# Gated short convolution and dilated ALiBi attention layer with RMS norms

A Trainium2 kernel in Tile, and a series of changes to it. Each change is traced through the code, then its result is given.

The kernel normalises `x`, transposes it, splits it into float32r high and low parts, and forms the input projections other than V, which takes plain products, with a seven-product block scheme in `sec`, storing the results in DRAM tiles. The three dilated windows become one softmax per head: `tab` carries the distance and minus the log of how many windows hold each key, `scores` writes negated logits with a running minimum and their exponentials into `pr` tiles, and `values` transposes them on TensorE and multiplies by V. `divide` and `spread` normalise a pair of heads and store it in `o_dram`, while `conv_out` runs the convolution output projection between and after the heads. The last part merges both branches into `mhi` and `mlo`, multiplies by `w_o`, adds `x` and normalises again. SBUF pools are stacked from a left and a right side, tiles of one tag share a fixed number of slots, and tracked accesses to SBUF, PSUM and DRAM tiles order the engines and DMAs.

## The reference

~~~python
import math
import jax, jax.numpy as jnp
from jax import lax
import numpy as np
D_MODEL = 1024
BATCH = 1
SEQ = 1024
DEPTH = 1
D_CONV = D_MODEL
CONV_WIDTH = 3
N_HEADS = 16
HEAD_DIM = 64
D_ATTN = N_HEADS * HEAD_DIM
ATTN_PATTERNS = ((128, 1), (512, 4), (2048, 16))
QB = 128
IN_COLS = 4 * D_CONV + 4 * D_ATTN + 2 * D_MODEL
EPS = 1e-6
kernel_name = "hybrid_gated_shortconv_dilated_alibi_attn"
def rms_norm(x, g):
    xf = x.astype(jnp.float32)
    y = xf * lax.rsqrt(jnp.mean(xf * xf, axis=-1, keepdims=True) + EPS)
    return (y * g.astype(jnp.float32)).astype(x.dtype)
def alibi_slopes(n_heads):
    return jnp.exp2(-8.0 * jnp.arange(1, n_heads + 1, dtype=jnp.float32) / n_heads)
def causal_depthwise_conv(u, w):
    return lax.conv_general_dilated(
        u, w.astype(u.dtype)[:, None, :], window_strides=(1,),
        padding=[(CONV_WIDTH - 1, 0)],
        dimension_numbers=("NWC", "WIO", "NWC"),
        feature_group_count=u.shape[-1])
def dilated_window_attention(q, k, v, window, dilation, slopes):
    B, S, H, Dh = q.shape
    d = dilation
    win = window // dilation
    assert win == QB
    L = S // d
    nb = -(-L // QB)
    Lp = nb * QB
    def to_sub(t):
        t = t.reshape(B, L, d, H, Dh)
        return jnp.pad(t, ((0, 0), (0, Lp - L), (0, 0), (0, 0), (0, 0)))
    qs = (to_sub(q) * (Dh ** -0.5)).reshape(B, nb, QB, d, H, Dh)
    def key_blocks(t):
        tp = jnp.pad(to_sub(t), ((0, 0), (QB, 0), (0, 0), (0, 0), (0, 0)))
        prev = tp[:, :Lp].reshape(B, nb, QB, d, H, Dh)
        cur = tp[:, QB:QB + Lp].reshape(B, nb, QB, d, H, Dh)
        return jnp.concatenate([prev, cur], axis=2)
    kb = key_blocks(k)
    vb = key_blocks(v)
    s = jnp.einsum("bnqrhe,bnkrhe->bnrhqk", qs, kb,
                   preferred_element_type=jnp.float32)
    q_loc = jnp.arange(QB)[:, None] + QB
    k_loc = jnp.arange(2 * QB)[None, :]
    delta = q_loc - k_loc
    key_sub = jnp.arange(nb)[:, None] * QB - QB + jnp.arange(2 * QB)[None, :]
    valid = ((delta >= 0) & (delta <= win))[None] & (key_sub >= 0)[:, None, :]
    bias = -slopes[:, None, None] * (d * delta).astype(jnp.float32)[None]
    s = jnp.where(valid[None, :, None, None], s + bias, -jnp.inf)
    m = jnp.max(s, axis=-1, keepdims=True)
    p = jnp.exp(s - m)
    den = jnp.sum(p, axis=-1)
    lse = m[..., 0] + jnp.log(den)
    o = jnp.einsum("bnrhqk,bnkrhe->bnqrhe", p, vb.astype(jnp.float32))
    o = o / jnp.transpose(den, (0, 1, 4, 2, 3))[..., None]
    o = o.reshape(B, Lp, d, H, Dh)[:, :L].reshape(B, S, H, Dh)
    lse = jnp.transpose(lse, (0, 1, 4, 2, 3)).reshape(B, Lp, d, H)[:, :L].reshape(B, S, H)
    return o, lse
def mixture_of_dilations(q, k, v, slopes):
    outs, lses = [], []
    for window, dilation in ATTN_PATTERNS:
        o, lse = dilated_window_attention(q, k, v, window, dilation, slopes)
        outs.append(o)
        lses.append(lse)
    alpha = jax.nn.softmax(jnp.stack(lses, axis=0), axis=0)
    o = jnp.sum(alpha[..., None] * jnp.stack(outs, axis=0), axis=0)
    return o.astype(q.dtype)
def hybrid_mixer(h, w_in, b_merge, conv_w, w_out_conv, w_out_attn, w_o):
    B, S, _ = h.shape
    proj = jnp.einsum("bsd,dc->bsc", h, w_in)
    splits = np.cumsum([D_CONV] * 4 + [D_ATTN] * 4 + [D_MODEL])
    xc, bg, cg, zc, q, k, v, za, g_conv, g_attn = jnp.split(proj, splits, axis=-1)
    c = causal_depthwise_conv(cg * xc, conv_w)
    y_conv = jnp.einsum("bsc,cd->bsd", jax.nn.silu(zc) * bg * c, w_out_conv)
    shp = (B, S, N_HEADS, HEAD_DIM)
    o = mixture_of_dilations(q.reshape(shp), k.reshape(shp), v.reshape(shp),
                             alibi_slopes(N_HEADS)).reshape(B, S, D_ATTN)
    y_attn = jnp.einsum("bsc,cd->bsd", jax.nn.silu(za) * o, w_out_attn)
    g_conv = jax.nn.sigmoid(g_conv + b_merge[:D_MODEL])
    g_attn = jax.nn.sigmoid(g_attn + b_merge[D_MODEL:])
    merged = g_conv * y_conv + g_attn * y_attn
    return jnp.einsum("bsd,de->bse", merged, w_o)
def setup_inputs(seed: int = 0) -> dict:
    key = jax.random.key(seed)
    ks = jax.random.split(key, 10)
    f32 = jnp.float32
    x = jax.random.normal(ks[0], (BATCH, SEQ, D_MODEL), f32)
    norm_g = 1.0 + 0.02 * jax.random.normal(ks[1], (DEPTH, D_MODEL), f32)
    w_in = jax.random.normal(ks[2], (DEPTH, D_MODEL, IN_COLS), f32) * D_MODEL ** -0.5
    b_merge = 0.01 * jax.random.normal(ks[3], (DEPTH, 2 * D_MODEL), f32)
    conv_w = jax.random.normal(ks[4], (DEPTH, CONV_WIDTH, D_CONV), f32) * CONV_WIDTH ** -0.5
    w_out_conv = jax.random.normal(ks[5], (DEPTH, D_CONV, D_MODEL), f32) * D_CONV ** -0.5
    w_out_attn = jax.random.normal(ks[6], (DEPTH, D_ATTN, D_MODEL), f32) * D_ATTN ** -0.5
    w_o = jax.random.normal(ks[7], (DEPTH, D_MODEL, D_MODEL), f32) * D_MODEL ** -0.5
    final_g = 1.0 + 0.02 * jax.random.normal(ks[8], (D_MODEL,), f32)
    return {"x": x, "norm_g": norm_g, "w_in": w_in, "b_merge": b_merge,
            "conv_w": conv_w, "w_out_conv": w_out_conv, "w_out_attn": w_out_attn,
            "w_o": w_o, "final_g": final_g}
def reference(x, norm_g, w_in, b_merge, conv_w, w_out_conv, w_out_attn, w_o, final_g):
    h = x
    for layer in range(DEPTH):
        u = rms_norm(h, norm_g[layer])
        h = h + hybrid_mixer(u, w_in[layer], b_merge[layer], conv_w[layer],
                             w_out_conv[layer], w_out_attn[layer], w_o[layer])
    return rms_norm(h, final_g)
_drawn_inputs = setup_inputs
def setup_inputs(seed=0):
    import zlib
    import numpy as np
    out = dict(_drawn_inputs(seed))
    spreads = {}
    factors = {'norm_g': 3.994, 'b_merge': 29.547, 'final_g': 8.952}
    for name, (base, spread) in spreads.items():
        noise = np.random.default_rng([zlib.crc32(name.encode()), seed]).standard_normal(out[name].shape)
        drawn = base * np.exp(spread * noise) if base else spread * noise
        out[name] = __import__('jax').numpy.asarray(drawn.astype(out[name].dtype))
    for name, factor in factors.items():
        out[name] = (out[name] * factor).astype(out[name].dtype)
    return out
~~~

## The kernel

This version passes the check below.

~~~python
import math
from contextlib import ExitStack
import numpy as np
import concourse.bass as bass
import concourse.tile as tile
from concourse import mybir
from concourse.masks import make_identity
from concourse._compat import with_exitstack
F32 = mybir.dt.float32
F32R = mybir.dt.float32r
AF = mybir.ActivationFunctionType
OP = mybir.AluOpType
PSUM = bass.MemoryType.PSUM
DRAM = bass.MemoryType.DRAM
P = 128
S = 1024
D = 1024
NK = D // P
NH = 16
HD = 64
NP = NH // 2
NB = S // P
EPS = 1e-6
BIG = 1e30
SLOPES = [float(np.exp2(np.float32(-8.0 * (i + 1) / NH))) for i in range(NH)]
def f(ap):
    return ap.bitcast(F32)
@with_exitstack
def layer(ctx, tc, x, norm_g, w_blk, w_v, b_merge, conv_w, w_conv, w_attn, w_o, final_g, tab, sel_in, out):
    nc = tc.nc
    ctx.enter_context(nc.allow_low_precision("float32 operands are split exactly into float32r pairs"))
    const = ctx.enter_context(tc.tile_pool(name="const", bufs=1, reuse_waits="tile"))
    wr = ctx.enter_context(tc.tile_pool(name="wr", bufs=4, reuse_waits="tile"))
    small = ctx.enter_context(tc.tile_pool(name="small", bufs=4, reuse_waits="tile"))
    dram = ctx.enter_context(tc.tile_pool(name="dram", bufs=1, space=DRAM))
    ps = ctx.enter_context(tc.tile_pool(name="ps", bufs=1, space=PSUM))
    ident = const.tile([P, P], F32, name="ident")
    make_identity(nc, ident)
    bm = const.tile([P, 16], F32, name="bm")
    nc.gpsimd.dma_start(bm, b_merge)
    cw = const.tile([P, NK, 3], F32, name="cw")
    nc.gpsimd.dma_start(cw, conv_w)
    v_dram = dram.tile([NP, P, NB * 256], F32, name="v_dram")
    o_dram = dram.tile([NP, P, S], F32, name="o_dram")
    m_dram = dram.tile([NK, P, S], F32, name="m_dram")
    r_dram = dram.tile([NP, 32, P], F32, name="r_dram")
    z_dram = dram.tile([NK, P, S], F32, name="z_dram")
    y_dram = dram.tile([2, NK, P, S], F32, name="y_dram")
    g_dram = dram.tile([2, NK, P, S], F32, name="g_dram")
    qk_dram = dram.tile([NP, 4, P, S], F32, name="qk_dram")
    turn = {}
    def bank(first=0, n=8):
        i = turn[first, n] = (turn.get((first, n), -1) + 1) % n
        return ps.tile([P, 512], F32, tag=f"bank{first + i}", name="bank")
    def split(hi, lo, src, eng=None):
        nc.scalar.copy(hi, src)
        (eng or nc.vector).tensor_sub(lo, src, f(hi))
    def load_w(src, eng=None):
        raw = wr.tile([P, NK, P], F32, tag="raw", name="raw")
        nc.sync.dma_start(raw, src)
        hi = wp.tile([P, NK, P], F32R, name="w_hi")
        lo = wp.tile([P, NK, P], F32R, name="w_lo")
        split(hi, lo, raw, eng)
        return hi, lo
    def mm3(pt, w, m, h):
        whi, wlo = w
        t = slice(h * 512, h * 512 + 512)
        for k, (mhi, mlo) in enumerate(m):
            nc.tensor.matmul(pt, whi[:, k, :], mhi[:, t], start=(k == 0), stop=False)
            nc.tensor.matmul(pt, whi[:, k, :], mlo[:, t], start=False, stop=False)
            nc.tensor.matmul(pt, wlo[:, k, :], mhi[:, t], start=False, stop=(k == NK - 1))
    def rstd_of(ss, y):
        a = small.tile([P, 1], F32, name="rs_a")
        nc.vector.tensor_scalar(a, ss, 1.0 / D, EPS, op0=OP.mult, op1=OP.add)
        r = small.tile([P, 1], F32, name="rs_r")
        nc.scalar.activation(r, a, AF.Sqrt)
        y0 = small.tile([P, 1], F32, name="rs_y")
        nc.vector.reciprocal(y0, r)
        t = small.tile([P, 1], F32, name="rs_t")
        nc.vector.scalar_tensor_tensor(t, y0, y0, a, op0=OP.mult, op1=OP.mult)
        nc.vector.tensor_scalar(y, t, -3.0, y0, op0=OP.add, op1=OP.mult)
    u_cm = tc.tile_pool(name="upool", bufs=1, side="right", reuse_waits="tile")
    upool = u_cm.__enter__()
    H = NK // 2
    def pair_of(pool, name):
        return (pool.tile([P, H, 512], F32R, name=f"{name}_hi", bufs=1), pool.tile([P, H, 512], F32R, name=f"{name}_lo", bufs=1))
    ub = {n: pair_of(upool, n) for n in ("b11", "b21", "b22", "t1", "t2", "t3", "t4")}
    with tc.tile_pool(name="p0", bufs=2, reuse_waits="tile") as p0:
        ub["b12"] = pair_of(p0, "b12")
        gb = p0.tile([P, D], F32, name="gb", bufs=1)
        xt = {}
        def load_x(i):
            xt[i] = p0.tile([P, D], F32, name="xt", bufs=3)
            nc.sync.dma_start(xt[i], x[i * P:(i + 1) * P, :])
        wv = {}
        def load_v(c):
            wv[c] = []
            raw = [wr.tile([P, H, 256], F32, name="raw") for _ in range(2)]
            for j in range(2):
                nc.sync.dma_start(raw[j], w_v[c, :, H * j:H * j + H, :])
            for j in range(2):
                hi = p0.tile([P, H, 256], F32R, name="v_hi", bufs=3)
                lo = p0.tile([P, H, 256], F32R, name="v_lo", bufs=3)
                split(hi, lo, raw[j], nc.gpsimd)
                wv[c].append((hi, lo))
        load_x(0)
        nc.sync.dma_start(gb, norm_g.to_broadcast([P, D]))
        nc.vector.tensor_scalar(gb, gb, -0.5, None, op0=OP.mult)
        load_v(0)
        load_x(1)
        def quads(t):
            n = "1" if t < 4 else "2"
            return ub["b1" + n], ub["b2" + n], slice((t % 4) * P, (t % 4 + 1) * P)
        for t in range(NB):
            if t + 2 < NB:
                load_x(t + 2)
            sq = p0.tile([P, D], mybir.dt.bfloat16, name="sq", bufs=1)
            ss = small.tile([P, 1], F32, name="ss")
            nc.scalar.activation(sq, xt[t], AF.Square, accum_out=ss)
            rs = small.tile([P, 1], F32, name="rs")
            rstd_of(ss, rs)
            xs = xt[t]
            nc.vector.scalar_tensor_tensor(xs, xt[t], rs, gb, op0=OP.mult, op1=OP.mult)
            tt = quads(t)[2]
            for g, qd in enumerate(quads(t)[:2]):
                pt = bank(0, 5).rearrange("p (k q) -> p k q", k=4)
                for k in range(4):
                    nc.tensor.transpose(pt[:, k, :], xs[:, (4 * g + k) * P:(4 * g + k + 1) * P], ident)
                split(qd[0][:, :, tt], qd[1][:, :, tt], pt)
        def halves(tile_):
            return tile_[:, :D // 2], tile_[:, D // 2:]
        def sums():
            for j in range(4):
                q = {n: [f(x[:, :, j * P:(j + 1) * P]) for x in ub[n]] for n in ("b11", "b12", "b21", "b22")}
                last = None
                for n in ("t1", "t2", "t3", "t4"):
                    d, e = (v.rearrange("p (k q) -> p k q", k=H) for v in halves(p0.tile([P, D], F32, tag="xt", name="tsum", bufs=3)))
                    if n == "t1":
                        nc.vector.tensor_sub(d, q["b12"][0], q["b11"][0])
                        nc.vector.tensor_sub(e, q["b12"][1], q["b11"][1])
                        nc.vector.tensor_add(d, d, e)
                    elif n == "t3":
                        nc.vector.tensor_sub(d, last, q["b11"][0])
                        nc.vector.tensor_sub(d, d, q["b11"][1])
                    else:
                        b = q["b22" if n == "t2" else "b21"]
                        nc.vector.tensor_sub(d, b[0], last)
                        nc.vector.tensor_add(d, d, b[1])
                    if n in ("t1", "t2"):
                        last = d
                    split(ub[n][0][:, :, j * P:(j + 1) * P], ub[n][1][:, :, j * P:(j + 1) * P], d, nc.gpsimd)
        for c in range(4):
            if c:
                load_v(c)
            for t in range(NB):
                q1, q2_, tt = quads(t)
                pv = bank(5, 3)[:, :256]
                for k in range(NK):
                    mhi, mlo = (q1, q2_)[k // H]
                    hi, lo = wv[c][k // H]
                    kk = k % H
                    nc.tensor.matmul(pv, mhi[:, kk, tt], hi[:, kk, :], start=(k == 0), stop=False)
                    nc.tensor.matmul(pv, mhi[:, kk, tt], lo[:, kk, :], start=False, stop=False)
                    nc.tensor.matmul(pv, mlo[:, kk, tt], hi[:, kk, :], start=False, stop=(k == NK - 1))
                v2 = p0.tile([P, 4, 2, HD], F32R, name="v2")
                split(v2[:, :, 0, :], v2[:, :, 1, :], pv.rearrange("p (h d) -> p h d", h=4))
                nc.sync.dma_start(
                    v_dram[2 * c:2 * c + 2, :, t * 256:(t + 1) * 256].rearrange("n p e -> p n e"),
                    f(v2).rearrange("p (n a) s d -> p n (a s d)", n=2))
        sums()
    T1, T2 = slice(0, 512), slice(512, 1024)
    pa_cm = tc.tile_pool(name="pa", bufs=2, side="right", reuse_waits="tile")
    pa = pa_cm.__enter__()
    pc_cm = tc.tile_pool(name="pc", bufs=1, reuse_waits="tile")
    pc = pc_cm.__enter__()
    def sec(c1, c2):
        raw = [wr.tile([P, NK, P], F32, name="raw") for _ in range(2)]
        for r, c in zip(raw, (c1, c2)):
            nc.sync.dma_start(r, w_blk[c])
        a11, a12, a21, a22 = raw[0][:, :H], raw[0][:, H:], raw[1][:, :H], raw[1][:, H:]
        sm = {n: pa.tile([P, H, P], F32, name=n, bufs=1) for n in ("s1", "s2", "s3", "s4")}
        nc.vector.tensor_add(sm["s1"], a21, a22)
        nc.vector.tensor_sub(sm["s2"], sm["s1"], a11)
        nc.vector.tensor_sub(sm["s3"], a11, a21)
        nc.vector.tensor_sub(sm["s4"], a12, sm["s2"])
        def prod(a, b):
            hi = pa.tile([P, H, P], F32R, name="a_hi", bufs=3)
            lo = pa.tile([P, H, P], F32R, name="a_lo", bufs=3)
            split(hi, lo, a)
            mhi, mlo = ub[b]
            pt = bank()
            for k in range(H):
                nc.tensor.matmul(pt, hi[:, k], mhi[:, k], start=k == 0, stop=False)
                nc.tensor.matmul(pt, hi[:, k], mlo[:, k], start=False, stop=False)
                nc.tensor.matmul(pt, lo[:, k], mhi[:, k], start=False, stop=k == H - 1)
            return pt
        def keep(name, a, b):
            v = pa.tile([P, 512], F32, name=name)
            nc.scalar.copy(v, prod(a, b))
            return v
        def added(a, b, v):
            pt = prod(a, b)
            o = pa.tile([P, 512], F32, name="sec_o", bufs=3)
            nc.vector.tensor_add(o, pt, v)
            return o
        x1 = keep("x1", a11, "b11")
        yield 0, T1, added(a12, "b21", x1)
        x5 = keep("x5", sm["s1"], "t1")
        x7 = keep("x7", sm["s3"], "t3")
        u2 = added(sm["s2"], "t2", x1)
        nc.vector.tensor_add(x7, x7, u2)
        nc.vector.tensor_add(u2, u2, x5)
        nc.vector.tensor_add(x5, x7, x5)
        yield 1, T2, x5
        yield 1, T1, added(a22, "t4", x7)
        yield 0, T2, added(sm["s4"], "b22", u2)
    def out_tile():
        return pa.tile([P, 512], F32, name="sg")
    for p in range(0, NP, 2):
        for s_ in range(2):
            for i, t, v in sec(32 + 8 * s_ + p, 33 + 8 * s_ + p):
                hi = pc.tile([P, 512], F32R, name="qk_hi", bufs=1)
                lo = pc.tile([P, 512], F32R, name="qk_lo", bufs=1)
                if s_ == 0:
                    nc.scalar.mul(hi, v, -0.125)
                    nc.vector.scalar_tensor_tensor(lo, v, -0.125, f(hi), op0=OP.mult, op1=OP.subtract)
                else:
                    split(hi, lo, v)
                nc.sync.dma_start(qk_dram[p + i, 2 * s_, :, t], f(hi))
                nc.sync.dma_start(qk_dram[p + i, 2 * s_ + 1, :, t], f(lo))
    for c in range(0, NK, 2):
        xc = pc.tile([P, 2, S], F32, name="xc", bufs=1)
        uu = pc.tile([P, 2, 2 + S], F32, name="uu", bufs=1)
        nc.gpsimd.memset(uu[:, :, 0:2], 0.0)
        for i, t, v in sec(c, c + 1):
            nc.scalar.copy(xc[:, i, t], v)
        for i, t, v in sec(16 + c, 17 + c):
            nc.vector.tensor_mul(uu[:, i, 2 + t.start:2 + t.stop], v, xc[:, i, t])
        cv = xc
        for i in range(2):
            w3 = cw[:, c + i]
            nc.scalar.mul(cv[:, i], uu[:, i, 2:2 + S], w3[:, 2:3])
            for j in (1, 0):
                nc.vector.scalar_tensor_tensor(cv[:, i], uu[:, i, j:j + S], w3[:, j:j + 1], cv[:, i], op0=OP.mult, op1=OP.add)
        for i, t, v in sec(8 + c, 9 + c):
            nc.vector.tensor_mul(cv[:, i, t], v, cv[:, i, t])
        for i, t, v in sec(24 + c, 25 + c):
            sg = out_tile()
            nc.scalar.activation(sg, v, AF.Sigmoid)
            nc.vector.tensor_mul(sg, v, sg)
            nc.vector.tensor_mul(sg, sg, cv[:, i, t])
            hi = pc.tile([P, 512], F32R, name="qk_hi", bufs=1)
            lo = pc.tile([P, 512], F32R, name="qk_lo", bufs=1)
            split(hi, lo, sg, nc.gpsimd)
            nc.sync.dma_start(y_dram[0, c + i, :, t], f(hi))
            nc.sync.dma_start(y_dram[1, c + i, :, t], f(lo))
    pc_cm.__exit__(None, None, None)
    at0 = ctx.enter_context(ExitStack())
    ap0 = at0.enter_context(tc.tile_pool(name="at0", bufs=1, reuse_waits="tile"))
    tb = ap0.tile([P, 2, S], F32, name="tb")
    nc.sync.dma_start(tb, tab)
    q2, kh, kl, bias = {}, {}, {}, {}
    def load_qk(hd, pool):
        p, a = divmod(hd, 2)
        n = slice(64 * a, 64 * a + 64)
        for dst, name, src in ((q2, "q2", (0, 1)), (kh, "kh", (2, 2)), (kl, "kl", (3, 3))):
            d = dst[hd] = pool.tile([P, S], F32R, name=name, bufs=1)
            for j in range(2):
                nc.sync.dma_start(f(d[64 * j:64 * j + 64]), qk_dram[p, src[j], n, :])
        bias[hd] = ap0.tile([P, S], F32, name="bias", bufs=2)
        if hd == 0:
            nc.vector.scalar_tensor_tensor(bias[hd], tb[:, 0, :], SLOPES[hd], tb[:, 1, :], op0=OP.mult, op1=OP.add)
        else:
            nc.gpsimd.tensor_scalar(bias[hd], tb[:, 0, :], SLOPES[hd], None, op0=OP.mult)
            nc.gpsimd.tensor_add(bias[hd], bias[hd], tb[:, 1, :])
    load_qk(0, ap0)
    for c in range(0, NK, 2):
        for i, t, v in sec(48 + c, 49 + c):
            sg = out_tile()
            nc.scalar.activation(sg, v, AF.Sigmoid)
            nc.vector.tensor_mul(sg, v, sg)
            nc.sync.dma_start(z_dram[c + i, :, t], sg)
    for s_ in range(2):
        for c in range(0, NK, 2):
            for i, t, v in sec(56 + 8 * s_ + c, 57 + 8 * s_ + c):
                sg = out_tile()
                b = 8 * s_ + c + i
                nc.scalar.activation(sg, v, AF.Sigmoid, bias=bm[:, b:b + 1])
                nc.sync.dma_start(g_dram[s_, c + i, :, t], sg)
    pa_cm.__exit__(None, None, None)
    u_cm.__exit__(None, None, None)
    wp = ctx.enter_context(tc.tile_pool(name="wp", bufs=2, side="right", reuse_waits="tile"))
    y_cm = tc.tile_pool(name="yp", bufs=1, side="right", reuse_waits="tile")
    yp = y_cm.__enter__()
    ghi = yp.tile([P, NK, S], F32R, name="ghi")
    glo = yp.tile([P, NK, S], F32R, name="glo")
    wk_cm = tc.tile_pool(name="wkb", bufs=1, side="right", reuse_waits="tile")
    work = wk_cm.__enter__()
    wc = {}
    def conv_out(c, h, pool, banks=(7, 1)):
        if h == 0:
            gc = wr.tile([P, S], F32, tag="raw", name="raw")
            nc.sync.dma_start(gc, g_dram[0, c])
            wc[c] = load_w(w_conv[c], nc.gpsimd), gc
        w, gc = wc[c]
        t = slice(h * 512, h * 512 + 512)
        py = bank(*banks)
        mm3(py, w, [(ghi[:, k], glo[:, k]) for k in range(NK)], h)
        sg = pool.tile([P, 512], F32, tag="otmp", name="sg", bufs=1 if pool is not work else 3)
        nc.vector.tensor_mul(sg, py, gc[:, t])
        nc.sync.dma_start(m_dram[c, :, t], sg)
    ap1 = at0.enter_context(tc.tile_pool(name="at1", bufs=1, reuse_waits="tile"))
    am = {}
    def load_act(c, hi, lo):
        nc.sync.dma_start(f(hi), z_dram[c])
        nc.sync.dma_start(f(lo), o_dram[c])
        for h in range(2):
            t = slice(h * 512, h * 512 + 512)
            act = work.tile([P, 512], F32, tag="otmp", name="act", bufs=3)
            nc.vector.tensor_mul(act, f(hi[:, t]), f(lo[:, t]))
            split(hi[:, t], lo[:, t], act)
        am[c] = hi, lo
    def act_tiles(*where):
        return [pool.tile([P, S], F32R, tag=tag, name=f"a_{tag}", bufs=bufs) for pool, tag, bufs in where]
    with tc.tile_pool(name="at", bufs=2, reuse_waits="tile") as at:
        diag = [at.tile([P, 2, 2, 256], F32R, name=f"diag{i}", bufs=1) for i in range(2)]
        for dg in diag:
            for s_ in range(2):
                nc.gpsimd.memset(f(dg[:, s_, 1, 0:P]), 0.0)
        vp, den = {}, {}
        sel = at.tile([4, P], F32R, name="sel", bufs=1)
        sel_raw = at.tile([4, P], F32, name="sel_raw", bufs=1)
        nc.gpsimd.dma_start(sel_raw, sel_in)
        nc.scalar.copy(sel, sel_raw)
        def load_head(hd):
            p, a = divmod(hd, 2)
            if hd:
                load_qk(hd, ap1 if a else ap0)
            vp[hd] = at.tile([P, NB, P], F32R, name="vp")
            nc.sync.dma_start(f(vp[hd]), v_dram[p].rearrange("p (b a c) -> p a b c", b=NB, a=2)[:, a])
            if a == 0:
                den[p] = at.tile([P, 2, NB], F32, name="den")
        CH = {1: [256], 2: [256], 3: [384], 4: [512], 5: [384, 256], 6: [512, 256], 7: [512, 384], 8: [512, 512]}
        nd = [0]
        ot = {}
        def scores(hd, bp):
            p, a = divmod(hd, 2)
            rows = {}
            for b in (bp, bp + 1):
                nk = (b + 1) * P
                rows[b] = pr = (ap0 if b < 4 else at).tile([P, nk], F32, name=f"pr{b}", bufs=1)
                nm = None
                c0 = 0
                for n in CH[b + 1]:
                    sc = bank(0, 2)
                    qs = q2[hd][:, b * P:(b + 1) * P]
                    nc.tensor.matmul(sc[:, :n], qs, kh[hd][:, c0:c0 + n], start=True, stop=False)
                    nc.tensor.matmul(sc[:, :n], qs, kl[hd][:, c0:c0 + n], start=False, stop=True)
                    m = min(n, nk - c0)
                    off = S - nk + c0
                    nm2 = small.tile([P, 1], F32, name="nm", bufs=6)
                    nc.vector.tensor_tensor_reduce(
                        pr[:, c0:c0 + m], sc[:, :m], bias[hd][:, off:off + m], 1.0,
                        3.0e38 if nm is None else nm, OP.add, OP.min, nm2)
                    nm = nm2
                    c0 += n
                nc.scalar.activation(pr[:, :nk], pr[:, :nk], AF.Exp, bias=nm, scale=-1.0, accum_out=den[p][:, a, b:b + 1])
            return rows
        po = [None]
        def values(hd, bp, rows):
            p, a = divmod(hd, 2)
            if bp % 4 == 0:
                po[0] = bank(6, 1)
            oc = po[0][:, (bp % 4) * P:(bp % 4) * P + 256]
            for kb in range(0, bp + 2, 2):
                pt = bank(2, 4).rearrange("p (k q) -> p k q", k=2)
                last = kb == bp
                for j in range(2):
                    for i, b in enumerate((bp, bp + 1)):
                        if kb + j <= b:
                            nc.tensor.transpose(pt[:, j, i * P:(i + 1) * P], rows[b][:, (kb + j) * P:(kb + j + 1) * P], ident)
                if last:
                    pp = diag[nd[0] % 2]
                    nd[0] += 1
                    split(pp[:, 0, 0, :], pp[:, 1, 0, :], pt[:, 0, :])
                    split(pp[:, 0, 1, P:], pp[:, 1, 1, P:], pt[:, 1, P:])
                else:
                    pp = at.tile([P, 2, 2, 256], F32R, name="pp", bufs=3)
                    split(pp[:, 0], pp[:, 1], pt)
                for j in range(2):
                    vs = vp[hd][:, kb + j, :]
                    nc.tensor.matmul(oc, vs, pp[:, 0, j, :], start=(kb + j == 0), stop=False)
                    nc.tensor.matmul(oc, vs, pp[:, 1, j, :], start=False, stop=(kb + j == bp + 1))
            if bp % 4 == 2:
                t = slice((bp - 2) * P, (bp + 2) * P)
                n = slice(64 * a, 64 * a + 64)
                tmp = at.tile([P, 512], F32, name="otmp", bufs=1)
                nc.scalar.copy(tmp[n], po[0][0:64, :])
                nc.scalar.copy(ot[p][n, t], po[0][64:128, :])
                nc.gpsimd.tensor_add(ot[p][n, t], ot[p][n, t], tmp[n])
        rrow = {}
        def divide(p):
            r = small.tile([P, 16], F32, name="rden")
            nc.vector.reciprocal(r, den[p].rearrange("p a b -> p (a b)"))
            r2 = small.tile([P, 2, 16], F32R, name="rden2")
            split(r2[:, 0], r2[:, 1], r)
            pt = bank(2, 4)
            nc.tensor.transpose(pt[:32, :P], f(r2).rearrange("p s n -> p (s n)"), ident)
            rt = small.tile([32, P], F32, name="rt", bufs=1)
            nc.scalar.copy(rt, pt[:32, :P])
            nc.sync.dma_start(r_dram[p], rt)
            rows = at.tile([4, S], F32R, name="rrow", bufs=1)
            nc.sync.dma_start(f(rows), r_dram[p].rearrange("(r b) q -> r (b q)", r=4))
            rrow[p] = rows
        def spread(p):
            for h in range(2):
                t = slice(h * 512, h * 512 + 512)
                pb = bank(2, 4)
                nc.tensor.matmul(pb, sel, rrow[p][:, t], start=True, stop=True)
                nc.vector.tensor_mul(ot[p][:, t], pb, ot[p][:, t])
            nc.sync.dma_start(o_dram[p], ot[p])
        units = [(hd, bp) for hd in range(NH) for bp in range(0, NB, 2)]
        load_head(0)
        LOOK = 2
        G0 = 2
        FILLS = [2, 3, 4, 5, 6, 7, 8, 9, 10, 11, 12, 13]
        FILL = len(FILLS)
        ready = [scores(*u) for u in units[:LOOK]]
        for i, (hd, bp) in enumerate(units):
            if bp == 0:
                if hd % 2 == 0:
                    ot[hd // 2] = at.tile([P, S], F32, name="ot")
                if hd + 1 < NH:
                    load_head(hd + 1)
            if i + LOOK < len(units):
                ready.append(scores(*units[i + LOOK]))
            if (hd, bp) == (NH - 2, 6):
                ab = ap0.tile([P, 2, S], F32R, tag="tb", name="a_tb")
                load_act(0, ab[:, 0], ab[:, 1])
                load_act(1, *act_tiles((ap0, "q2", 1), (ap0, "kh", 1)))
                load_act(2, *act_tiles((ap0, "kl", 1), (ap0, "bias", 2)))
            if (hd, bp) == (NH - 1, 4):
                load_act(3, *act_tiles((ap1, "q2", 1), (ap1, "kh", 1)))
                load_act(4, *act_tiles((ap1, "kl", 1), (ap0, "bias", 2)))
            values(hd, bp, ready.pop(0))
            if G0 <= i < G0 + NK:
                c = i - G0
                for g, src in ((ghi, y_dram[0, c]), (glo, y_dram[1, c])):
                    nc.vector.tensor_copy(g[:, c, 0:1], den[hd // 2][:, hd % 2, bp:bp + 1])
                    nc.sync.dma_start(f(g[:, c]), src)
            if bp == 6:
                if hd in FILLS:
                    conv_out(*divmod(FILLS.index(hd), 2), at)
                if hd % 2 == 1:
                    divide(hd // 2)
                elif hd:
                    spread(hd // 2 - 1)
                if hd == NH - 1:
                    spread(NP - 1)
                    conv_out(*divmod(FILL, 2), at)
                    for i in range(FILL + 1, 2 * NK):
                        conv_out(*divmod(i, 2), work, (2, 4))
    cb_cm = tc.tile_pool(name="cb", bufs=1, reuse_waits="tile")
    cb = cb_cm.__enter__()
    for c in range(5, NK):
        load_act(c, *act_tiles((cb, f"hi{c}", 1), (cb, f"lo{c}", 1)))
    wk_cm.__exit__(None, None, None)
    y_cm.__exit__(None, None, None)
    work = ctx.enter_context(tc.tile_pool(name="work", bufs=2, side="right", reuse_waits="tile"))
    mp = ctx.enter_context(tc.tile_pool(name="mp", bufs=1, side="right", reuse_waits="tile"))
    mhi = mp.tile([P, NK, S], F32R, name="mhi")
    mlo = mp.tile([P, NK, S], F32R, name="mlo")
    def load_o(n, pool):
        hi = pool.tile([P, NK, 512], F32R, name=f"o_hi{n}")
        lo = pool.tile([P, NK, 512], F32R, name=f"o_lo{n}")
        for k in range(0, NK, 2):
            raw = wr.tile([P, 2, 512], F32, tag="raw", name="raw")
            nc.sync.dma_start(raw, w_o[n, :, k:k + 2, :])
            split(hi[:, k:k + 2, :], lo[:, k:k + 2, :], raw)
        return hi, lo
    for c in range(NK):
        w = load_w(w_attn[c])
        m1 = wr.tile([P, S], F32, tag="raw", name="raw")
        nc.gpsimd.dma_start(m1, m_dram[c])
        gc = wr.tile([P, S], F32, tag="raw", name="raw")
        nc.gpsimd.dma_start(gc, g_dram[1, c])
        for h in range(2):
            t = slice(h * 512, h * 512 + 512)
            py = bank()
            mm3(py, w, [am[k] for k in range(NK)], h)
            sg = work.tile([P, 512], F32, name="sg")
            nc.vector.tensor_mul(sg, py, gc[:, t])
            nc.gpsimd.tensor_add(sg, sg, m1[:, t])
            split(mhi[:, c, t], mlo[:, c, t], sg)
    wo = [load_o(0, mp)]
    cb_cm.__exit__(None, None, None)
    at0.close()
    with tc.tile_pool(name="fo", bufs=1, reuse_waits="tile") as fo:
        wo.append(load_o(1, fo))
        fg = wr.tile([P, D], F32, tag="raw", name="raw")
        nc.gpsimd.dma_start(fg, final_g.to_broadcast([P, D]))
        nc.vector.tensor_scalar(fg, fg, -0.5, None, op0=OP.mult)
        xr, ssq = [], []
        for n in range(2):
            hi, lo = wo[n]
            cs = slice(n * 512, n * 512 + 512)
            for t in range(NB):
                tt = slice(t * P, (t + 1) * P)
                if n == 0:
                    xr.append(fo.tile([P, D], F32, name=f"xr{t}"))
                    nc.sync.dma_start(xr[t], x[tt, :])
                po = bank()
                for k in range(NK):
                    nc.tensor.matmul(po, mhi[:, k, tt], hi[:, k, :], start=(k == 0), stop=False)
                    nc.tensor.matmul(po, mhi[:, k, tt], lo[:, k, :], start=False, stop=False)
                    nc.tensor.matmul(po, mlo[:, k, tt], hi[:, k, :], start=False, stop=(k == NK - 1))
                nc.vector.tensor_add(xr[t][:, cs], po, xr[t][:, cs])
                if n == 0:
                    ssq.append(fo.tile([P, 2], F32, name=f"ssq{t}"))
                sq = wr.tile([P, 512], F32, tag="raw", name="raw")
                nc.scalar.activation(sq, xr[t][:, cs], AF.Square, accum_out=ssq[t][:, n:n + 1])
                if n == 1:
                    ss = small.tile([P, 1], F32, name="ss")
                    nc.vector.tensor_add(ss, ssq[t][:, 0:1], ssq[t][:, 1:2])
                    rs = small.tile([P, 1], F32, name="rs")
                    rstd_of(ss, rs)
                    for h in range(2):
                        hs = slice(h * 512, h * 512 + 512)
                        nc.vector.scalar_tensor_tensor(xr[t][:, hs], xr[t][:, hs], rs, fg[:, hs], op0=OP.mult, op1=OP.mult)
                        nc.sync.dma_start(out[tt, hs], xr[t][:, hs])
def _table():
    d = (np.arange(P)[:, None] + (S - P) - np.arange(S)[None, :]).astype(np.int64)
    mult = ((d <= 128).astype(np.int64) + ((d % 4 == 0) & (d <= 512)) + (d % 16 == 0)) * (d >= 0)
    neg = np.where(mult > 0, -np.log(np.maximum(mult, 1)), BIG)
    return np.stack([np.maximum(d, 0).astype(np.float32), neg.astype(np.float32)], axis=1)
def kernel(x, norm_g, w_in, b_merge, conv_w, w_out_conv, w_out_attn, w_o, final_g):
    import concourse.bacc as _bacc
    from concourse.bass_utils import run_bass_kernel_spmd as _run
    def blocks(w, n):
        k, c = w.shape
        return np.ascontiguousarray(w.reshape(k // P, P, c // n, n).transpose(2, 1, 0, 3))
    w_in = np.asarray(w_in)[0]
    others = np.concatenate([w_in[:, :6 * D], w_in[:, 7 * D:]], axis=1)
    arrays = {
        "x": np.asarray(x).reshape(S, D),
        "norm_g": np.asarray(norm_g).reshape(1, D),
        "w_blk": blocks(others, P),
        "w_v": blocks(w_in[:, 6 * D:7 * D], 256),
        "b_merge": np.asarray(b_merge).reshape(16, P).T,
        "conv_w": np.asarray(conv_w).reshape(3, NK, P).transpose(2, 1, 0),
        "w_conv": blocks(np.asarray(w_out_conv)[0], P),
        "w_attn": blocks(np.asarray(w_out_attn)[0], P),
        "w_o": blocks(np.asarray(w_o)[0], 512),
        "final_g": np.asarray(final_g).reshape(1, D),
        "tab": _table(),
        "sel": np.tile(np.repeat(np.eye(2, dtype=np.float32), HD, axis=1), (2, 1)),
    }
    nc = _bacc.Bacc("TRN2", target_bir_lowering=False, num_devices=1)
    ins, args = {}, []
    for name, a in arrays.items():
        a = np.ascontiguousarray(a)
        ins[f"in_{name}"] = a
        args.append(nc.dram_tensor(f"in_{name}", a.shape, F32, kind="ExternalInput").ap())
    out = nc.dram_tensor("out_0", (S, D), F32, kind="ExternalOutput").ap()
    with tile.TileContext(nc, schedule_with_timeline_sim=True) as tc:
        layer(tc, *args, out)
    r = _run(nc, [ins], core_ids=[0])
    return r.results[0]["out_0"].reshape(1, S, D)
~~~

## The check

Each version is built for the chip and then run in the instruction-level simulator with its race detector on. The run must end, and the outputs must be finite and agree with the reference within bounds. A version can fail by a data race (a PSUM bank conflict among them), a semaphore race, a deadlock, NaN or inf, wrong values, a read of memory that it has not written, or a refusal by the build. The simulator fills memory that was never written with NaN and refuses most reads of bytes that still belong to an earlier tile. Tile gives a tile its slot at its first write; tiles of one tag take their slots in the order in which the code first writes them, while other ready work may be reordered; a deadlock over slots is found when the kernel is built.

## Change 1, to the kernel above

~~~diff
--- before.py
+++ after.py
@@ -200,7 +200,7 @@
             return v
         def added(a, b, v):
             pt = prod(a, b)
-            o = pa.tile([P, 512], F32, name="sec_o", bufs=3)
+            o = pa.tile([P, 512], F32, name="sec_o", bufs=4)
             nc.vector.tensor_add(o, pt, v)
             return o
         x1 = keep("x1", a11, "b11")
@@ -398,7 +398,6 @@
                 nc.scalar.copy(tmp[n], po[0][0:64, :])
                 nc.scalar.copy(ot[p][n, t], po[0][64:128, :])
                 nc.gpsimd.tensor_add(ot[p][n, t], ot[p][n, t], tmp[n])
-        rrow = {}
         def divide(p):
             r = small.tile([P, 16], F32, name="rden")
             nc.vector.reciprocal(r, den[p].rearrange("p a b -> p (a b)"))
@@ -411,20 +410,16 @@
             nc.sync.dma_start(r_dram[p], rt)
             rows = at.tile([4, S], F32R, name="rrow", bufs=1)
             nc.sync.dma_start(f(rows), r_dram[p].rearrange("(r b) q -> r (b q)", r=4))
-            rrow[p] = rows
-        def spread(p):
             for h in range(2):
                 t = slice(h * 512, h * 512 + 512)
                 pb = bank(2, 4)
-                nc.tensor.matmul(pb, sel, rrow[p][:, t], start=True, stop=True)
+                nc.tensor.matmul(pb, sel, rows[:, t], start=True, stop=True)
                 nc.vector.tensor_mul(ot[p][:, t], pb, ot[p][:, t])
             nc.sync.dma_start(o_dram[p], ot[p])
         units = [(hd, bp) for hd in range(NH) for bp in range(0, NB, 2)]
         load_head(0)
         LOOK = 2
-        G0 = 2
-        FILLS = [2, 3, 4, 5, 6, 7, 8, 9, 10, 11, 12, 13]
-        FILL = len(FILLS)
+        FILL = 12
         ready = [scores(*u) for u in units[:LOOK]]
         for i, (hd, bp) in enumerate(units):
             if bp == 0:
@@ -443,20 +438,18 @@
                 load_act(3, *act_tiles((ap1, "q2", 1), (ap1, "kh", 1)))
                 load_act(4, *act_tiles((ap1, "kl", 1), (ap0, "bias", 2)))
             values(hd, bp, ready.pop(0))
-            if G0 <= i < G0 + NK:
-                c = i - G0
-                for g, src in ((ghi, y_dram[0, c]), (glo, y_dram[1, c])):
-                    nc.vector.tensor_copy(g[:, c, 0:1], den[hd // 2][:, hd % 2, bp:bp + 1])
-                    nc.sync.dma_start(f(g[:, c]), src)
             if bp == 6:
-                if hd in FILLS:
-                    conv_out(*divmod(FILLS.index(hd), 2), at)
+                if hd == 0:
+                    for g in (ghi, glo):
+                        nc.vector.tensor_copy(g[:, :, 0:1], den[0][:, 0, :, None])
+                    for c in range(NK):
+                        nc.sync.dma_start(f(ghi[:, c]), y_dram[0, c])
+                        nc.sync.dma_start(f(glo[:, c]), y_dram[1, c])
+                elif hd <= FILL:
+                    conv_out(*divmod(hd - 1, 2), at)
                 if hd % 2 == 1:
                     divide(hd // 2)
-                elif hd:
-                    spread(hd // 2 - 1)
                 if hd == NH - 1:
-                    spread(NP - 1)
                     conv_out(*divmod(FILL, 2), at)
                     for i in range(FILL + 1, 2 * NK):
                         conv_out(*divmod(i, 2), work, (2, 4))
@@ -500,7 +493,7 @@
         fg = wr.tile([P, D], F32, tag="raw", name="raw")
         nc.gpsimd.dma_start(fg, final_g.to_broadcast([P, D]))
         nc.vector.tensor_scalar(fg, fg, -0.5, None, op0=OP.mult)
-        xr, ssq = [], []
+        xr = []
         for n in range(2):
             hi, lo = wo[n]
             cs = slice(n * 512, n * 512 + 512)
@@ -515,19 +508,14 @@
                     nc.tensor.matmul(po, mhi[:, k, tt], lo[:, k, :], start=False, stop=False)
                     nc.tensor.matmul(po, mlo[:, k, tt], hi[:, k, :], start=False, stop=(k == NK - 1))
                 nc.vector.tensor_add(xr[t][:, cs], po, xr[t][:, cs])
-                if n == 0:
-                    ssq.append(fo.tile([P, 2], F32, name=f"ssq{t}"))
-                sq = wr.tile([P, 512], F32, tag="raw", name="raw")
-                nc.scalar.activation(sq, xr[t][:, cs], AF.Square, accum_out=ssq[t][:, n:n + 1])
                 if n == 1:
+                    sq = work.tile([P, D], F32, tag="ld", name="sq2")
                     ss = small.tile([P, 1], F32, name="ss")
-                    nc.vector.tensor_add(ss, ssq[t][:, 0:1], ssq[t][:, 1:2])
+                    nc.scalar.activation(sq, xr[t], AF.Square, accum_out=ss)
                     rs = small.tile([P, 1], F32, name="rs")
                     rstd_of(ss, rs)
-                    for h in range(2):
-                        hs = slice(h * 512, h * 512 + 512)
-                        nc.vector.scalar_tensor_tensor(xr[t][:, hs], xr[t][:, hs], rs, fg[:, hs], op0=OP.mult, op1=OP.mult)
-                        nc.sync.dma_start(out[tt, hs], xr[t][:, hs])
+                    nc.vector.scalar_tensor_tensor(xr[t], xr[t], rs, fg, op0=OP.mult, op1=OP.mult)
+                    nc.sync.dma_start(out[tt, :], xr[t])
 def _table():
     d = (np.arange(P)[:, None] + (S - P) - np.arange(S)[None, :]).astype(np.int64)
     mult = ((d <= 128).astype(np.int64) + ((d % 4 == 0) & (d <= 512)) + (d % 16 == 0)) * (d >= 0)
~~~

The change gives `sec_o` a fourth buffer, folds `spread` into `divide`, loads `ghi` and `glo` together after head 0, and squares each final row at once into a `work` tile tagged `ld`. Two things are to be checked: whether `pa` with four `sec_o` buffers fits in SBUF beside `upool` and `ap0`, and whether `work` with `ld` fits beside `mp`, `ap0`, `ap1` and `cb`.

When `at0` opens, `const`, `wr` and `small` hold 0.66 + 16 + 2.19 = 18.84 KiB per partition. `upool` holds seven pairs of 8 KiB tiles, 112 KiB. `pa` holds `s1` to `s4` 8, `a_hi` and `a_lo` 12, `x1`, `x5` and `x7` 12, `sg` 4 and four `sec_o` 8, together 44 KiB. `ap0` holds `tb` 8, `q2`, `kh` and `kl` 12, two `bias` 8 and `pr0` to `pr3` 5, together 33 KiB. The sum is 207.84 KiB, and the Trainium skill, "SBUF — State Buffer", leaves 208 usable, so this place holds.

`work` has `bufs=2`, so `sg` takes 4 KiB and `ld` of [P, D] takes 8, for the pool's whole life. `mp` holds `mhi` and `mlo` 64 and `o_hi0` and `o_lo0` 32. `cb_cm.__exit__` and `at0.close()` stand after `load_o(0, mp)`, so `ap0`, `ap1` and `cb` are still open beside `wp`.

The sum is 18.84 + 33 + 12 + 24 + 16 + 12 + 96 = 211.84 KiB. It exceeds 208, and `mp`, the last of these to open, cannot be placed.

Verdict: the build refuses it.

Result: the version was refused by the build.

~~~text
ValueError: Not enough space for pool "mp" with 96 kb per partition, max_allocated=0 in MemoryType.SB. There was 92 kb per partition left
  Pool allocated at kernel.py:463
  line 554, in kernel: layer(tc, *args, out)
~~~

## Change 2, to the kernel above

~~~diff
--- before.py
+++ after.py
@@ -200,7 +200,7 @@
             return v
         def added(a, b, v):
             pt = prod(a, b)
-            o = pa.tile([P, 512], F32, name="sec_o", bufs=3)
+            o = pa.tile([P, 512], F32, name="sec_o", bufs=4)
             nc.vector.tensor_add(o, pt, v)
             return o
         x1 = keep("x1", a11, "b11")
@@ -348,7 +348,7 @@
             rows = {}
             for b in (bp, bp + 1):
                 nk = (b + 1) * P
-                rows[b] = pr = (ap0 if b < 4 else at).tile([P, nk], F32, name=f"pr{b}", bufs=1)
+                rows[b] = pr = at.tile([P, nk], F32, name=f"pr{b}", bufs=1)
                 nm = None
                 c0 = 0
                 for n in CH[b + 1]:
@@ -398,7 +398,6 @@
                 nc.scalar.copy(tmp[n], po[0][0:64, :])
                 nc.scalar.copy(ot[p][n, t], po[0][64:128, :])
                 nc.gpsimd.tensor_add(ot[p][n, t], ot[p][n, t], tmp[n])
-        rrow = {}
         def divide(p):
             r = small.tile([P, 16], F32, name="rden")
             nc.vector.reciprocal(r, den[p].rearrange("p a b -> p (a b)"))
@@ -411,20 +410,16 @@
             nc.sync.dma_start(r_dram[p], rt)
             rows = at.tile([4, S], F32R, name="rrow", bufs=1)
             nc.sync.dma_start(f(rows), r_dram[p].rearrange("(r b) q -> r (b q)", r=4))
-            rrow[p] = rows
-        def spread(p):
             for h in range(2):
                 t = slice(h * 512, h * 512 + 512)
                 pb = bank(2, 4)
-                nc.tensor.matmul(pb, sel, rrow[p][:, t], start=True, stop=True)
+                nc.tensor.matmul(pb, sel, rows[:, t], start=True, stop=True)
                 nc.vector.tensor_mul(ot[p][:, t], pb, ot[p][:, t])
             nc.sync.dma_start(o_dram[p], ot[p])
         units = [(hd, bp) for hd in range(NH) for bp in range(0, NB, 2)]
         load_head(0)
         LOOK = 2
-        G0 = 2
-        FILLS = [2, 3, 4, 5, 6, 7, 8, 9, 10, 11, 12, 13]
-        FILL = len(FILLS)
+        FILL = 12
         ready = [scores(*u) for u in units[:LOOK]]
         for i, (hd, bp) in enumerate(units):
             if bp == 0:
@@ -443,20 +438,18 @@
                 load_act(3, *act_tiles((ap1, "q2", 1), (ap1, "kh", 1)))
                 load_act(4, *act_tiles((ap1, "kl", 1), (ap0, "bias", 2)))
             values(hd, bp, ready.pop(0))
-            if G0 <= i < G0 + NK:
-                c = i - G0
-                for g, src in ((ghi, y_dram[0, c]), (glo, y_dram[1, c])):
-                    nc.vector.tensor_copy(g[:, c, 0:1], den[hd // 2][:, hd % 2, bp:bp + 1])
-                    nc.sync.dma_start(f(g[:, c]), src)
             if bp == 6:
-                if hd in FILLS:
-                    conv_out(*divmod(FILLS.index(hd), 2), at)
+                if hd == 0:
+                    for g in (ghi, glo):
+                        nc.vector.tensor_copy(g[:, :, 0:1], den[0][:, 0, :, None])
+                    for c in range(NK):
+                        nc.sync.dma_start(f(ghi[:, c]), y_dram[0, c])
+                        nc.sync.dma_start(f(glo[:, c]), y_dram[1, c])
+                elif hd <= FILL:
+                    conv_out(*divmod(hd - 1, 2), at)
                 if hd % 2 == 1:
                     divide(hd // 2)
-                elif hd:
-                    spread(hd // 2 - 1)
                 if hd == NH - 1:
-                    spread(NP - 1)
                     conv_out(*divmod(FILL, 2), at)
                     for i in range(FILL + 1, 2 * NK):
                         conv_out(*divmod(i, 2), work, (2, 4))
@@ -500,7 +493,7 @@
         fg = wr.tile([P, D], F32, tag="raw", name="raw")
         nc.gpsimd.dma_start(fg, final_g.to_broadcast([P, D]))
         nc.vector.tensor_scalar(fg, fg, -0.5, None, op0=OP.mult)
-        xr, ssq = [], []
+        xr = []
         for n in range(2):
             hi, lo = wo[n]
             cs = slice(n * 512, n * 512 + 512)
@@ -515,19 +508,14 @@
                     nc.tensor.matmul(po, mhi[:, k, tt], lo[:, k, :], start=False, stop=False)
                     nc.tensor.matmul(po, mlo[:, k, tt], hi[:, k, :], start=False, stop=(k == NK - 1))
                 nc.vector.tensor_add(xr[t][:, cs], po, xr[t][:, cs])
-                if n == 0:
-                    ssq.append(fo.tile([P, 2], F32, name=f"ssq{t}"))
-                sq = wr.tile([P, 512], F32, tag="raw", name="raw")
-                nc.scalar.activation(sq, xr[t][:, cs], AF.Square, accum_out=ssq[t][:, n:n + 1])
                 if n == 1:
+                    sq = work.tile([P, D], F32, tag="ld", name="sq2")
                     ss = small.tile([P, 1], F32, name="ss")
-                    nc.vector.tensor_add(ss, ssq[t][:, 0:1], ssq[t][:, 1:2])
+                    nc.scalar.activation(sq, xr[t], AF.Square, accum_out=ss)
                     rs = small.tile([P, 1], F32, name="rs")
                     rstd_of(ss, rs)
-                    for h in range(2):
-                        hs = slice(h * 512, h * 512 + 512)
-                        nc.vector.scalar_tensor_tensor(xr[t][:, hs], xr[t][:, hs], rs, fg[:, hs], op0=OP.mult, op1=OP.mult)
-                        nc.sync.dma_start(out[tt, hs], xr[t][:, hs])
+                    nc.vector.scalar_tensor_tensor(xr[t], xr[t], rs, fg, op0=OP.mult, op1=OP.mult)
+                    nc.sync.dma_start(out[tt, :], xr[t])
 def _table():
     d = (np.arange(P)[:, None] + (S - P) - np.arange(S)[None, :]).astype(np.int64)
     mult = ((d <= 128).astype(np.int64) + ((d % 4 == 0) & (d <= 512)) + (d % 16 == 0)) * (d >= 0)
~~~

The change allocates every `pr` tile from `at`, gives `sec_o` four buffers, folds `spread` into `divide`, loads `ghi` and `glo` after head 0, and squares whole final rows into `work` tag `ld`. Two things are to be checked: whether `work` with `ld` fits in SBUF beside `mp`, `ap0`, `ap1` and `cb`, and whether `ghi` and `glo` are wholly loaded before `conv_out` reads them.

`ap0` now holds `tb` 8, `q2`, `kh` and `kl` 12 and two `bias` 8, so 28 KiB. When `mp` opens, the sum is 18.84 for `const`, `wr` and `small`, 28, `ap1` 12, `cb` 24, `wp` 16, `work` 4 + 8 for `sg` and `ld`, and `mp` 96: 206.84 KiB. `at` grows to 61.13 beside 58.84 on its side and `wp`, `yp` and `wkb` at 86, which gives 205.97. `upool` 112 and `pa` 44 beside `ap0` give 202.84, and beside `pc`, about 20, less. `fo`, now 64 without `ssq`, beside `wp`, `work` and `mp` gives 206.84. The Trainium skill, "SBUF — State Buffer", leaves 208 usable, so every pool fits.

At head 0, `bp == 6`, the `tensor_copy` reads eight `den` entries, all written by the `Exp` of `scores` for that head. Sixteen DMAs then write `ghi[:, c]` and `glo[:, c]` for `c` 0 to 7, all 1024 columns. The first `conv_out` comes at head 1, and its `mm3` reads are tracked accesses ordered behind those DMAs. Heads 1 to 12 give indices 0 to 11, and the tail gives 12 to 15. Each odd head's `divide` stores `o_dram[p]`; pairs 0 to 4 end by head 9, before `load_act` at heads 14 and 15, and pairs 5 to 7 by head 15, before the `load_act` calls after the loop.

Verdict: it passes the check.

Result: the version passed the check.

## Change 3, on top of change 2

~~~diff
--- before.py
+++ after.py
@@ -329,9 +329,9 @@
                 nc.gpsimd.memset(f(dg[:, s_, 1, 0:P]), 0.0)
         vp, den = {}, {}
         sel = at.tile([4, P], F32R, name="sel", bufs=1)
-        sel_raw = at.tile([4, P], F32, name="sel_raw", bufs=1)
-        nc.gpsimd.dma_start(sel_raw, sel_in)
-        nc.scalar.copy(sel, sel_raw)
+        sel_raw = wr.tile([P, S], F32, tag="raw", name="raw")
+        nc.gpsimd.dma_start(sel_raw[:4, :P], sel_in)
+        nc.scalar.copy(sel, sel_raw[:4, :P])
         def load_head(hd):
             p, a = divmod(hd, 2)
             if hd:
@@ -348,7 +348,7 @@
             rows = {}
             for b in (bp, bp + 1):
                 nk = (b + 1) * P
-                rows[b] = pr = at.tile([P, nk], F32, name=f"pr{b}", bufs=1)
+                rows[b] = pr = (ap0 if b < 4 else at).tile([P, 512 if b == 2 else nk], F32, name=f"pr{b}", bufs=1)
                 nm = None
                 c0 = 0
                 for n in CH[b + 1]:
~~~

The change stages `sel_in` through a `raw` tile of `wr` instead of its own tile, and allocates `pr0` to `pr3` from `ap0`, with `pr2` widened to 512 columns. Two things are to be checked: whether the copy into `sel` reads only bytes that the DMA into `sel_raw` wrote, and whether `ap0` fits in SBUF beside every pool open during its lifetime, `pa`, `cb`, `work` and `mp` included.

`sel_raw` is a [P, S] tile of `wr`, whose `raw` slots are already 4 KiB. The DMA writes `sel_raw[:4, :P]`, and `nc.scalar.copy(sel, sel_raw[:4, :P])` reads the same 4 partitions and 128 columns into the [4, P] tile `sel`. The copy is a tracked read ordered behind the DMA, and no unwritten byte is read. This place holds.

`ap0` holds `tb` 8, `q2`, `kh` and `kl` 12, two `bias` 8, and now `pr0` 0.5, `pr1` 1, `pr2` 2 and `pr3` 2, so 33.5 KiB. `at0` opens while `upool` (112) and `pa` are open; with the four `sec_o` buffers of the version it starts from, `pa` is 8 + 12 + 12 + 8 + 4 = 44. `const`, `wr` and `small` add 18.84. The sum is 208.34 KiB against the 208 that the Trainium skill, "SBUF — State Buffer", leaves usable, so `at0` cannot be placed.

A second excess stands at `mp`: 18.84 + 33.5 + 12 + 24 + 16 + 12 + 96 = 212.34 KiB. `at0` opens much earlier and is met first.

Verdict: the build refuses it.

Result: the version was refused by the build.

~~~text
ValueError: Not enough space for pool "at0" with 33.5 kb per partition, max_allocated=0 in MemoryType.SB. There was 33 kb per partition left
  Pool allocated at kernel.py:259
  line 554, in kernel: layer(tc, *args, out)
~~~

## Change 4, to the kernel above

~~~diff
--- before.py
+++ after.py
@@ -443,20 +443,18 @@
                 load_act(3, *act_tiles((ap1, "q2", 1), (ap1, "kh", 1)))
                 load_act(4, *act_tiles((ap1, "kl", 1), (ap0, "bias", 2)))
             values(hd, bp, ready.pop(0))
-            if G0 <= i < G0 + NK:
-                c = i - G0
-                for g, src in ((ghi, y_dram[0, c]), (glo, y_dram[1, c])):
-                    nc.vector.tensor_copy(g[:, c, 0:1], den[hd // 2][:, hd % 2, bp:bp + 1])
-                    nc.sync.dma_start(f(g[:, c]), src)
             if bp == 6:
-                if hd in FILLS:
-                    conv_out(*divmod(FILLS.index(hd), 2), at)
+                if hd == 0:
+                    for g in (ghi, glo):
+                        nc.vector.tensor_copy(g[:, :, 0:1], den[0][:, 0, :, None])
+                    for c in range(NK):
+                        nc.sync.dma_start(f(ghi[:, c]), y_dram[0, c])
+                        nc.sync.dma_start(f(glo[:, c]), y_dram[1, c])
+                elif hd <= FILL:
+                    conv_out(*divmod(hd - 1, 2), at)
                 if hd % 2 == 1:
                     divide(hd // 2)
-                elif hd:
-                    spread(hd // 2 - 1)
                 if hd == NH - 1:
-                    spread(NP - 1)
                     conv_out(*divmod(FILL, 2), at)
                     for i in range(FILL + 1, 2 * NK):
                         conv_out(*divmod(i, 2), work, (2, 4))
~~~

The change loads all of `ghi` and `glo` after head 0, runs `conv_out` on heads 1 to `FILL`, and takes the calls of `spread` out of the `bp == 6` block. Two things are to be checked: whether `ghi` and `glo` are wholly loaded before the first `conv_out` reads them, and whether every `o_dram[p]` is written with divided values before `load_act` reads it.

At head 0, `bp == 6`, the `tensor_copy` touches column 0 of the eight slabs, reading the eight `den[0][:, 0]` entries that head 0's `Exp` calls wrote as `accum_out`. Sixteen DMAs then fill `ghi[:, c]` and `glo[:, c]` for `c` 0 to 7 from `y_dram`, 1024 columns each. The first `conv_out` is traced at head 1, and its matmuls are tracked reads ordered behind these DMAs. `FILL` is still `len(FILLS)`, 12, so heads 1 to 12 and the tail cover indices 0 to 15. This place holds.

`divide(p)` ends at `rrow[p] = rows`; it neither scales `ot[p]` nor stores it. The multiplication by `pb` and `nc.sync.dma_start(o_dram[p], ot[p])` stand only in `spread`. Both of its calls are deleted, so no instruction writes any of the eight slabs of `o_dram`.

At unit (14, 6), `load_act(0, ...)` issues `nc.sync.dma_start(f(lo), o_dram[c])` and reads all 128 × 1024 values of a slab that was never written. The simulator fills such memory with NaN, so the values that this DMA reads are not finite.

Verdict: it produces NaN or inf.

Result: the version produced NaN or inf.

~~~text
NonfiniteError: o_dram_79 has 131072 nan elements, 100%
~~~
